# A change to a kernel

A Trainium2 kernel in raw Bass. Each change is traced through the code before it is run; then its result is given, and at the end why.

## The inputs

From the reference program:

~~~python
D_MODEL = 1024
BATCH = 1
SEQ = 256
DEPTH = 1
DEC_BATCH = 1
DEC_SEQ = 512
PAST_LEN = 128
GRID_W = 64
D_MIX = D_MODEL
D_ATTN = D_MIX // 2
D_CONV = D_MIX - D_ATTN
HEAD_DIM = 64
N_HEADS = D_ATTN // HEAD_DIM
NA_ROWS_MAX = 8
NA_COLS = 16
CONV_WIDTH = 31
N_GROUPS = 4
EXPERTS_PER_GROUP = 8
N_EXPERTS = N_GROUPS * EXPERTS_PER_GROUP
TOP_K = 2
D_EXPERT = D_MODEL // 2
MOE_BLOCK = 128
EPS = 1e-6
D_IN = 3 * D_ATTN + 2 * D_CONV
kernel_name = 'hymba_natten_conformer_hmoe_encoder'
_drawn_inputs = setup_inputs
def setup_inputs(seed: int = 0) -> dict:
    key = jax.random.key(seed)
    ks = jax.random.split(key, 24)
    f32 = jnp.float32
    nrm = lambda k, s, sc: jax.random.normal(k, s, f32) * sc
    return {
        'x_prompt': nrm(ks[0], (BATCH, SEQ, D_MODEL), 1.0),
        'x_sample': nrm(ks[1], (DEC_BATCH, DEC_SEQ, D_MODEL), 1.0),
        'norm1_g': 1.0 + nrm(ks[2], (DEPTH, D_MODEL), 0.02),
        'w_in': nrm(ks[3], (DEPTH, D_MODEL, D_IN), D_MODEL ** -0.5),
        'rpb': nrm(ks[4], (DEPTH, N_HEADS, 2 * NA_ROWS_MAX - 1, 2 * NA_COLS - 1), 0.1),
        'attn_out_g': 1.0 + nrm(ks[5], (DEPTH, D_ATTN), 0.02),
        'conv_w': nrm(ks[6], (DEPTH, CONV_WIDTH, D_CONV), CONV_WIDTH ** -0.5),
        'conv_b': nrm(ks[7], (DEPTH, D_CONV), 0.02),
        'conv_ln_g': 1.0 + nrm(ks[8], (DEPTH, D_CONV), 0.02),
        'conv_ln_b': nrm(ks[9], (DEPTH, D_CONV), 0.02),
        'conv_out_g': 1.0 + nrm(ks[10], (DEPTH, D_CONV), 0.02),
        'w_out': nrm(ks[11], (DEPTH, D_MIX, D_MODEL), D_MIX ** -0.5),
        'norm2_g': 1.0 + nrm(ks[12], (DEPTH, D_MODEL), 0.02),
        'w_group': nrm(ks[13], (DEPTH, D_MODEL, N_GROUPS), D_MODEL ** -0.5),
        'b_group': nrm(ks[14], (DEPTH, N_GROUPS), 0.01),
        'w_expert': nrm(ks[15], (DEPTH, N_GROUPS, D_MODEL, EXPERTS_PER_GROUP), D_MODEL ** -0.5),
        'b_expert': nrm(ks[16], (DEPTH, N_GROUPS, EXPERTS_PER_GROUP), 0.01),
        'w_e_gate': nrm(ks[17], (DEPTH, N_EXPERTS, D_MODEL, D_EXPERT), D_MODEL ** -0.5),
        'w_e_up': nrm(ks[18], (DEPTH, N_EXPERTS, D_MODEL, D_EXPERT), D_MODEL ** -0.5),
        'w_e_down': nrm(ks[19], (DEPTH, N_EXPERTS, D_EXPERT, D_MODEL), D_EXPERT ** -0.5),
        'final_g': 1.0 + nrm(ks[20], (D_MODEL,), 0.02),
    }
def setup_inputs(seed=0):
    import zlib
    import numpy as np
    out = dict(_drawn_inputs(seed))
    spreads = {}
    factors = {'conv_ln_g': 2.76,
     'conv_out_g': 2.671,
     'b_group': 15.766,
     'b_expert': 15.764,
     'final_g': 8.711,
     'attn_out_g': 4.898,
     'conv_ln_b': 5.516,
     'norm2_g': 3.916}
    for name, (base, spread) in spreads.items():
        noise = np.random.default_rng([zlib.crc32(name.encode()), seed]).standard_normal(out[name].shape)
        drawn = base * np.exp(spread * noise) if base else spread * noise
        out[name] = __import__('jax').numpy.asarray(drawn.astype(out[name].dtype))
    for name, factor in factors.items():
        out[name] = (out[name] * factor).astype(out[name].dtype)
    return out
~~~

## The kernel

This version passes the check below. Parts that the changes do not touch are left out, as marked.

~~~python
from contextlib import ExitStack
import numpy as np
import concourse.bass as bass
from concourse import mybir
ALU = mybir.AluOpType
ACT = mybir.ActivationFunctionType
F32 = mybir.dt.float32
F32R = mybir.dt.float32r
I32 = mybir.dt.int32
U32 = mybir.dt.uint32
AX = mybir.AxisListType
P = 128
# ... lines 13 to 127 left out
    work, before = {}, {}
    def add(name, after, cost=None):
        work[name] = (COST[name[0]] if cost is None else cost, {d for d in after if d is not None})
    def in_line(name, after, cost=None, line=None):
        key = line or name[0]
        add(name, list(after) + [before.get(key)], cost)
        before[key] = name
# ... lines 135 to 228 left out
        after = [("wlo", n)]
# ... lines 230 to 263 left out
    for name, (_, after) in work.items():
# ... lines 265 to 321 left out
def encoder(nc, x_prompt, x_sample, norm1, w_in, rpb, vectors, w_out, norm2, router_w, router_b,
# ... lines 323 to 333 left out
    with ExitStack() as ctx:
        def sb(name, shape, dt=F32):
            return ctx.enter_context(nc.sbuf_tensor(name, shape, dt))
        def sem(name):
            return ctx.enter_context(nc.semaphore(name))
# ... lines 339 to 466 left out
        before = hots[:, 0:SLOTS8 * E]
# ... lines 468 to 494 left out
        first_token, odd, odd_of = (t8[:].rearrange("p t e -> p (t e)")[:, 2 * NT * i:2 * NT * (i + 1)].rearrange("p (e t) -> p e t", e=2)
                                    for i in range(3))
        odd_of = odd_of.bitcast(U32)
        def summed(t):
            if t < RESIDENT:
                return ps[:, SPREAD_BANK:SPREAD_BANK + QS, t * QD:(t + 1) * QD]
            return ps[:, LATE_BANK[t]:LATE_BANK[t] + 2, :].rearrange("p a b -> p (a b)")
        def like_sums(a, t):
            return a.rearrange("p (s d) -> p s d", s=QS) if t < RESIDENT else a
        def roots_by(t):
            return BY_POWER + 2 * (t + 1 - BY_POWER)
        late_hot = junk[:, 0:T].rearrange("p (t n) -> p t n", t=NT)
        row_tokens = sb("row_tokens", [P, NB]); late_token = sb("late_token", [P, 1]); late_over = sb("late_over", [P, 1])
        late_at = sb("late_at", [P, NT])
        o = (NT + 2) * D - 2 * NB
        nobody = next_of_block(NB)
        idx = next_of_block(NB).bitcast(U32)
        odd_quarter = sb("odd_quarter", [P, 1])
        late_scales = sb("late_scales", [P, 2, 2])
        o = AFTER_BLOCKS
        late_rows = next_of_block(2 * QD)
        root_of = rf[:]
        row_idx, second = nobody[:].bitcast(U32), spare[:, QD:QD + NB]
        quarter_of = sb("quarter_of", [P, 1])
        third_tokens, third_sums = sb("third_tokens", [P, 2 * NT]), sb("third_sums", [P, 1])
        idx_of = [sb(f"idx_of{q}", [P, 1], U32) for q in range(2)]
        to_of = [sb(f"to_of{q}", [P, 1], U32) for q in range(2)]
        row_scales = once[:, QD:QD + (2 + RESIDENT) * NB].rearrange("p (i b) -> p i b", i=2 + RESIDENT)
        key_first, rank_at = sb("key_first", [P, E])[:], row_tokens[:, 0:E]
        scales_of = [sb(f"scales_of{q}", [P, 2 + RESIDENT]) for q in range(2)]
        even = sb("even", [1, MAXPAIRS]); cnt2 = sb("cnt2", [1, 2])
        table = sb("table", [1, 4 * E + 3], I32)
        ps = ctx.enter_context(nc.psum_tensor("ps", [P, 8, 512], F32))
        tile_in = [sem(f"tile_in{t}") for t in range(NT)]
        vec_in, small_in, norms_in = sem("vec_in"), sem("small_in"), sem("norms_in")
        n1_in, n1_spread = sem("n1_in"), sem("n1_spread")
        win_in = [sem(f"win_in{b}") for b in range(2)]
        wout_in = [sem(f"wout_in{b}") for b in range(2)]
        hi_done, split_done = sem("hi_done"), sem("split_done")
        hhi_done = sem("hhi_done")
        strip_out, raw_in = sem("strip_out"), [sem(f"raw_in{b}") for b in range(4)]
        consts = sem("consts")
        sq1, root1, xs_ready, xps, h_ready = sem("sq1"), sem("root1"), sem("xs_ready"), sem("xps"), sem("h_ready")
        win_done = sem("win_done")
        copy_done = sem("copy_done")
        sig_ready, z_done, conv_done = sem("sig_ready"), sem("z_done"), sem("conv_done")
        bias_ready, zero_out, ssc_ready = sem("bias_ready"), sem("zero_out"), sem("ssc_ready")
        s_done, neg_done, exp_done, pt_done, ptc_done, o_done, rinv_ready, inverse_done, attn_done = (
            sem("s_done"), sem("neg_done"), sem("exp_done"), sem("pt_done"), sem("ptc_done"), sem("o_done"),
            sem("rinv_ready"), sem("inverse_done"), sem("attn_done"))
        vout_done, asq_done, ssa_ps = sem("vout_done"), sem("asq_done"), sem("ssa_ps")
        dch = sem("dch")
        fir_done = sem("fir_done")
        pch = sem("pch")
        mean_done, xc_done, xsq_done, var_done, ssl_ready, rootl, rows_done, zn_done, silu_done = (
            sem("mean_done"), sem("xc_done"), sem("xsq_done"), sem("var_done"), sem("ssl_ready"), sem("rootl"),
            sem("rows_done"), sem("zn_done"), sem("silu_done"))
        asq_added, xsq_added, csq_added = sem("asq_added"), sem("xsq_added"), sem("csq_added")
        csq_done, ssc_done, ssa_done, rootc, roota = (
            sem("csq_done"), sem("ssc_done"), sem("ssa_done"), sem("rootc"), sem("roota"))
        ahi_done, a_done, chi_done, c_done = sem("ahi_done"), sem("a_done"), sem("chi_done"), sem("c_done")
        ohi_done, osplit_done = sem("ohi_done"), sem("osplit_done")
        wout_done, x2_done = sem("wout_done"), sem("x2_done")
        sq2, root2, h2_ready, x2t_done, x2t_ready, lg_done = (
            sem("sq2"), sem("root2"), sem("h2_ready"), sem("x2t_done"), sem("x2t_ready"), sem("lg_done"))
        part_done, part_copied = sem("part_done"), sem("part_copied")
        gd_ready, ge_ready, order_ready, order_ps, table_ready = (
            sem("gd_ready"), sem("ge_ready"), sem("order_ready"), sem("order_ps"),
            sem("table_ready"))
        h2_out, onehot_ready, idx_ps, idx_ready, idx_copied = (
            sem("h2_out"), sem("onehot_ready"), sem("idx_ps"), sem("idx_ready"), sem("idx_copied"))
        gate_in = [[sem(f"gate_in{s}{q}") for q in range(2)] for s in range(SLOTS)]
        up_in = [[sem(f"up_in{s}{q}") for q in range(2)] for s in range(SLOTS)]
        dn_in = [[sem(f"dn_in{s}{q}") for q in range(2)] for s in range(SLOTS)]
        lent_in = [sem(f"lent_in{b}") for b in range(2)]
        xb_turned, xt_ready, y_done, y_evac = sem("xb_turned"), sem("xt_ready"), sem("y_done"), sem("y_evac")
        xb_in, y_out = ([sem(f"{what}{q}") for q in range(2)] for what in ("xb_in", "y_out"))
        to_copied, gates_ps, gate_copied = (
            sem("to_copied"), sem("gates_ps"), sem("gate_copied"))
        xb_kept = sem("xb_kept")
        spread_in, hot_ready, spread_done = sem("spread_in"), sem("hot_ready"), sem("spread_done")
        gu_done, hb_ready, ht_ready = sem("gu_done"), sem("hb_ready"), sem("ht_ready")
        sg_ready = [sem(f"sg_ready{h}") for h in range(2)]
        pool_passed, gu_half = sem("pool_passed"), sem("gu_half")
        xf_done, first_in = sem("xf_done"), [sem(f"first_in{t}") for t in range(RESIDENT, NT)]
        base_ready = sem("base_ready")
        tokens_out, late_copied, late_ready, late_y, late_done = (
            sem("tokens_out"), sem("late_copied"), sem("late_ready"), sem("late_y"), sem("late_done"))
        mean_ready = sem("mean_ready")
        sqf, rootf, fin_done, out_done = sem("sqf"), sem("rootf"), sem("fin_done"), sem("out_done")
        block = ctx.enter_context(nc.Block())
        def columns(g):
            return g // 2, (slice(LS, T) if g % 2 else slice(0, LS)), (LP if g % 2 else LS)
        def fp32(a):
            return a.bitcast(F32)
        def split_of(run):
            return w_early if run in EARLY_RUNS else w_split
        def by_row(a, t):
            return a.rearrange("p (c r) -> p r c", r=RS if t < NTS else RP)
        def in_rows(a, t):
            return a.rearrange("p (r c) -> p r c", r=RS if t < NTS else RP)
        def logits(pe, t):
            pe.wait_ge(x2t_ready, t + 1)
            if t == 0:
                pe.wait_ge(h2_ready, 1)
            before = [b for b in range(t) if PARTS_BANK[b] == PARTS_BANK[t]]
            if before:
                pe.wait_ge(part_copied, 2 * before[-1] + 2)
            for k in range(KD):
                half = slice(64 * (k % 2), 64 * (k % 2) + NR)
                mm = pe.matmul(ps[half, PARTS_BANK[t], 0:P], wr[:, k, :], x2T[:, t % 2, k, :], start=(k < 2), stop=(k >= KD - 2))
            mm.then_inc(part_done, 1)
        def logits_by_token(pe, t):
            pe.wait_ge(part_copied, 2 * t + 2)
            pe.matmul(ps[:, LOGITS_BANK[t], t * NR:(t + 1) * NR], parts_T[:, t % 2, :], both_halves, start=True, stop=True).then_inc(lg_done, 1)
        @block.sync
        def _(sp):
            def load_win(run):
                if run >= 2:
                    sp.wait_ge(split_done, run - 1)
                col = run_column(run)
                sp.dma_start(w_raw[:, run % 2], w_in[0, :, col:col + P].rearrange("(k p) n -> p k n", p=P)
                             ).then_inc(win_in[run % 2], 16)
            for t in range(NT):
                sp.dma_start(x[:, t, :], rows_of(x_prompt, x_sample, t)).then_inc(tile_in[t], 16)
                if t == NTS - 1:
                    load_win(0)
            load_win(1)
            sp.dma_start(vec[:], vectors).then_inc(vec_in, 16)
            load_win(2)
            load_win(3)
            sp.dma_start(wr[:], router_w.rearrange("p (k n) -> p k n", k=KD)).then_inc(small_in, 16)
            sp.dma_start(n2_column[:], bass.AP(norm2.tensor, 0, [[1, P], [P, KD]]), allow_slow_non_contiguous=True).then_inc(small_in, 16)
            sp.dma_start(br[:], bass.AP(router_b.tensor, 0, [[0, P], [1, NR]])).then_inc(small_in, 16)
            sp.dma_start(n2_T[:], bass.AP(norm2.tensor, 0, [[KD, P], [1, KD]])).then_inc(small_in, 16)
            def load_raw(h):
                for v, (R, nq, q0, k0, nk) in enumerate(VARIANTS):
                    src = bass.AP(strips.tensor, h * STRIPS + STRIP_AT[v] + (R - 1) * nk,
                                  [[STRIP_ROWS[v] * nk, nq], [-nk, R], [1, R * nk]])
                    sp.dma_start(bias[:, h % 4, v, :], src).then_inc(raw_in[h % 4], 16)
            def load_w_out(n):
                freed, count = ((split_done, RUNS), (win_done, len(GROUP_AT)), (osplit_done, 2), (osplit_done, 1))[n]
                sp.wait_ge(freed, count)
                part, cols = n // 2, slice(n % 2 * OUT_COLS, (n % 2 + 1) * OUT_COLS)
                sp.dma_start(wo_raw[W_OUT_FROM[n]], w_out[0, (1 - part) * DA:(2 - part) * DA, cols].rearrange(
                    "(k p) n -> p k n", p=P)).then_inc(wout_in[W_OUT_FROM[n]], 16)
            def load_x(t):
                sp.dma_start(x[:, t, :], rows_of(x_prompt, x_sample, t)).then_inc(tile_in[t], 16)
            for what, *a in ORDER:
                if what == "load" and a[0] >= 4:
                    load_win(*a)
                elif what == "raws":
                    sp.wait_ge(strip_out, 16 * H * NV)
                    sp.wait_ge(xs_ready, NT)
                elif what == "rawl":
                    h, = a
                    if h >= 4:
                        sp.wait_ge(neg_done, 2 * NT * (h // 2 - 1))
                    load_raw(h)
                elif what == "wload":
                    load_w_out(*a)
                elif what == "xload":
                    n, = a
                    sp.wait_ge(s_done, 2 * (ASLOTS - NT * (1 - n)))
                    for t in X_BACK[4 * n:4 * (n + 1)]:
                        load_x(t)
            def in_order(s):
                for q in range(2):
                    ks = slice(q * KD // 2, (q + 1) * KD // 2)
                    yield gate_in[s][q], gate_w[s], w_gate, ks
                    yield up_in[s][q], up_w[s], w_up, ks
                for q in range(2):
                    yield dn_in[s][q], down_w[s], w_down, slice(q * KF // 2, (q + 1) * KF // 2)
            def weights_of(e, w, ks):
                return w[0, bass.ds(e, 1)].rearrange("e (p k) d -> p (e k) d", p=P)[:, ks, :]
            def load(e, landed, to, w, ks):
                sp.dma_start(to[:, ks, :], weights_of(e, w, ks)).then_inc(landed, 16)
            def load_some(e, s, first, end):
                for l in list(in_order(s))[first:end]:
                    load(e, *l)
            def expert_at(place):
                return sp.value_load(table[0:1, bass.ds(place + (3 * E + 2), 1)], min_val=0, max_val=E - 1)
            def end_of(place):
                return sp.value_load(table[0:1, bass.ds(place + 2 * E, 1)], min_val=1, max_val=MAXB)
            def load_expert(i, s):
                place = SLOTS * i + s
                e = expert_at(place)
                end = end_of(place - SLOTS)
                sp.wait_ge(gu_half, end)
                load_some(e, s, 0, 2)
                sp.wait_ge(gu_done, end)
                load_some(e, s, 2, 4)
                sp.wait_ge(y_done, end)
                load_some(e, s, 4, 6)
            sp.wait_ge(a_done, PAIRS)
            sp.wait_ge(ssa_done, 1)
            load_some(2, 2, 0, 4)
            pieces = [list(in_order(s)) for s in range(2)]
            early = [pieces[0][0:3], [pieces[1][1], pieces[1][3]]]
            sp.wait_ge(osplit_done, OUT_CHUNKS - 1)
            sp.wait_ge(wout_done, NT * OUT_CHUNKS // 2)
            for l in early[0]:
                load(0, *l)
            sp.wait_ge(osplit_done, OUT_CHUNKS)
            for l in early[1]:
                load(1, *l)
            def multiplied(n, t):
                sp.wait_ge(wout_done, OUT.index((n, t)) + 1)
            def store_h(t):
                sp.wait_ge(h2_ready, t + 1)
                sp.dma_start(h_whole[t * P:(t + 1) * P, :], h2[:, t, :]).then_inc(h2_out, 16)
            multiplied(OUT_CHUNKS - 1, 1)
            load(0, *pieces[0][3])
            store_h(0)
            store_h(1)
            multiplied(OUT_CHUNKS - 1, 3)
            load(0, *pieces[0][4])
            store_h(2)
            store_h(3)
            multiplied(OUT_CHUNKS - 2, NT - 1)
            for l in pieces[1][4:6]:
                load(1, *l)
            sp.wait_ge(h2_out, 16 * ON_SYNC)
            load_some(2, 2, 4, 6)
            multiplied(OUT_CHUNKS - 1, NT - 1)
            for t in range(ON_SYNC, NT):
                store_h(t)
            load(1, *pieces[1][0])
            load(0, *pieces[0][5])
            def load_lent(b):
                sp.wait_ge(sq2, 2 * b + 2)
                sp.wait_ge(h2_ready, 2 * b + 2)
                sp.wait_ge(x2t_done, 2 * b + 2)
                _, _, w, ks = pieces[0][b]
                sp.dma_start(lent[:, b], weights_of(SLOTS, w, ks)).then_inc(lent_in[b // 2], 16)
            sp.wait_ge(pool_passed, 1)
            load(1, *pieces[1][2])
            load_lent(0)
            sp.wait_ge(pool_passed, 2)
            load_lent(1)
            load_lent(2)
            sp.wait_ge(table_ready, 2)
            ahead, end = expert_at(2 * SLOTS), end_of(0)
            sp.wait_ge(gu_half, end)
            load_some(ahead, 0, 0, 2)
            sp.wait_ge(gu_done, end)
            load_some(SLOTS, 0, 3, 4)
            load_some(ahead, 0, 2, 3)
            sp.wait_ge(y_done, end)
            load_some(SLOTS, 0, 4, 6)
            for s in range(1, SLOTS):
                load_expert(1, s)
            ahead, end = expert_at(2 * SLOTS), end_of(SLOTS)
            sp.wait_ge(gu_done, end)
            load_some(ahead, 0, 3, 4)
            sp.wait_ge(y_done, end)
            load_some(ahead, 0, 5, 6)
            load_some(ahead, 0, 4, 5)
            for s in range(1, SLOTS):
                load_expert(2, s)
            with sp.Fori(3, E // SLOTS) as i:
                for s in range(SLOTS):
                    load_expert(i, s)
            for place in range(E // SLOTS * SLOTS, E):
                load_expert(place // SLOTS, place % SLOTS)
            sp.wait_ge(gates_ps, 1)
            sp.dma_start(fin_g, bass.AP(final_g.tensor, 0, [[0, P], [1, D]])).then_inc(norms_in, 16)
            sp.wait_ge(table_ready, 3)
            pairs = sp.value_load(table[0:1, 3 * E:3 * E + 1], min_val=(E - 7) // 2, max_val=MAXPAIRS)
            rest = sp.value_load(table[0:1, 3 * E + 1:3 * E + 2], min_val=2, max_val=3)
            sp.wait_ge(y_out[1], 16 * (pairs + 2))
            sp.wait_ge(y_out[0], 16 * (pairs + rest + 2))
            for t in range(RESIDENT, NT):
                for j in range(2):
                    landed = tile_in[t] if j else first_in[t - RESIDENT]
                    sp.dma_start(taken_at[t][:, j, :], results_whole[j * T + t * P:j * T + (t + 1) * P, :]).then_inc(landed, 16)
            for t in range(NT):
                sp.wait_ge(fin_done, t + 1)
                sp.dma_start(rows_of(y_prompt, y_sample, t), taken_at[t][:, 0, :]).then_inc(out_done, 16)
            sp.wait_ge(out_done, 16 * NT)
        @block.gpsimd
        def _(pool):
            n_link = [0]
            def link(ins):
                n_link[0] += 1
                ins.then_inc(pch, 1)
                pool.wait_ge(pch, n_link[0])
            link(nc.gpsimd.memset(ident[:], 0.0))
            link(nc.gpsimd.memset(tri[:], 0.0))
            nc.gpsimd.memset(half_neg[:], -0.5).then_inc(consts, 1)
            nc.gpsimd.affine_select(out=ident[:], in_=ident[:], compare_op=ALU.not_equal, fill=1.0, base=0,
                                    pattern=[[-1, P]], channel_multiplier=1).then_inc(consts, 1)
            nc.gpsimd.affine_select(out=tri[:], in_=tri[:], compare_op=ALU.is_ge, fill=1.0, base=0,
                                    pattern=[[-1, P]], channel_multiplier=1).then_inc(consts, 1)
            nc.gpsimd.memset(ones[:], 1.0).then_inc(consts, 1)
            nc.gpsimd.iota(w8[:], [[-1, EG]], base=EG, channel_multiplier=0,
                           allow_small_or_imprecise_dtypes=True).then_inc(consts, 1)
            nc.gpsimd.iota(w4[:], [[-1, G]], base=G, channel_multiplier=0,
                           allow_small_or_imprecise_dtypes=True).then_inc(consts, 1)
            link(nc.gpsimd.iota(thr[:], [[BLK, MAXN]], base=0, channel_multiplier=0, allow_small_or_imprecise_dtypes=True))
            nc.gpsimd.memset(thr[:, 0:1], -1.0).then_inc(consts, 1)
            link(nc.gpsimd.memset(again[:], 1.0))
            nc.gpsimd.memset(again[:].rearrange("p (e t) -> p e t", t=SLOTS8)[:, :, 0:1], 0.0).then_inc(consts, 1)
            nc.gpsimd.iota(even[:], [[2, MAXPAIRS]], base=8, channel_multiplier=0,
                           allow_small_or_imprecise_dtypes=True).then_inc(consts, 1)
            nc.gpsimd.iota(lane[:], [[1, P]], base=0, channel_multiplier=0,
                           allow_small_or_imprecise_dtypes=True).then_inc(consts, 1)
            nc.gpsimd.iota(block_row[:], [[BLK, NB]], base=0, channel_multiplier=0,
                           allow_small_or_imprecise_dtypes=True).then_inc(consts, 1)
            nc.gpsimd.iota(token[:], [[QS * P, 2 * NT]], base=QS, channel_multiplier=QS,
                           allow_small_or_imprecise_dtypes=True).then_inc(consts, 1)
            nc.gpsimd.iota(tile_at[:], [[P, NT]], base=1, channel_multiplier=0,
                           allow_small_or_imprecise_dtypes=True).then_inc(consts, 1)
            nc.gpsimd.memset(onesr[:], 1.0).then_inc(consts, 1)
            link(nc.gpsimd.iota(key_first, [[-1, E]], base=0, channel_multiplier=0, allow_small_or_imprecise_dtypes=True))
            nc.gpsimd.iota(key_first[:, 0:AT_ONCE], [[-BLK * MAXB, AT_ONCE]], base=-BLK * MAXB, channel_multiplier=0,
                           allow_small_or_imprecise_dtypes=True).then_inc(consts, 1)
            for (first, end, step), rank, by in PLACES:
                nc.gpsimd.iota(rank_at[:, first:end:step], [[by, len(range(first, end, step))]], base=rank, channel_multiplier=0,
                               allow_small_or_imprecise_dtypes=True).then_inc(consts, 1)
            nc.gpsimd.memset(ends[:, 0:1], 0.0).then_inc(consts, 1)
            def root(out, in_, scale, ready, n):
                link(nc.gpsimd.tensor_scalar(out, in_, scale, EPS, ALU.mult, ALU.add))
                nc.gpsimd.tensor_tensor(out, out, half_neg[:, 0:n], ALU.pow).then_inc(ready, 1)
            pool.wait_ge(consts, 1)
            for t in range(NT):
                pool.wait_ge(sq1, t + 1)
                root(r1[:, t:t + 1], ss1[:, t:t + 1], 1.0 / D, root1, 1)
            link(nc.gpsimd.memset(mask[:], 0.0))
            for v, (R, nq, q0, k0, nk) in enumerate(VARIANTS):
                n = min(nk, 48 - k0)
                lo = mask[:, v, :].rearrange("p (r c) -> p r c", r=R)[:, :, 0:n]
                link(nc.gpsimd.affine_select(out=lo, in_=lo, compare_op=ALU.is_ge, fill=NEG,
                                             base=R * (k0 - q0 + 8) + R - 1, pattern=[[0, R], [R, n]],
                                             channel_multiplier=-1))
                s = max(0, 16 - k0)
                hi = mask[:, v, :].rearrange("p (r c) -> p r c", r=R)[:, :, s:]
                nc.gpsimd.affine_select(out=hi, in_=hi, compare_op=ALU.is_ge, fill=NEG,
                                        base=R * (q0 - k0 + 7 - s), pattern=[[0, R], [-R, nk - s]],
                                        channel_multiplier=1).then_inc(consts, 1)
            def zero_rows(n, group):
                pool.wait_ge(win_done, group + 1)
                pool.dma_start(results_whole[P * ZEROED[n]:P * (ZEROED[n] + 1), :], spare[:]).then_inc(zero_out, 16)
            pool.wait_ge(xs_ready, NT)
            for what, *a in ORDER:
                if what == "win" and a[2] == parts_of(*a[:2]) - 1 and tuple(a[:2]) in ZERO_AFTER:
                    zero_rows(ZERO_AFTER[tuple(a[:2])], GROUP_AT[tuple(a[:2])])
                elif what == "roota":
                    pool.wait_ge(ssa_done, 1)
                    root(ra[:], ssa[:], 1.0 / DA, roota, NT)
                elif what == "rootl":
                    pool.wait_ge(ssl_ready, 1)
                    root(rl[:], ssl[:], 1.0 / DA, rootl, NT)
                elif what == "rootc":
                    pool.wait_ge(ssc_ready, 1)
                    root(rc[:], ssc[:], 1.0 / DA, rootc, NT)
                elif what == "root2":
                    t, = a
                    pool.wait_ge(sq2, t + 1)
                    root(r2[:, t:t + 1], ss2[:, t:t + 1], 1.0 / D, root2, 1)
            def load_rows(b, q):
                nc.gpsimd.tensor_copy(idx_of[q][:], row_idx[:, bass.ds(b, 1)]).then_inc(idx_copied, 1)
                pool.wait_ge(idx_copied, b - 2)
                pool.sem_inc(pool_passed, 1)
                fetch(q)
            def fetch(q):
                pool.indirect_dma_start(
                    out=xb2[q], out_offset=None, in_=h_rows,
                    in_offset=bass.IndirectOffsetOnAxis(ap=idx_of[q][:], axis=0),
                    bounds_check=QS * T - 1, oob_is_err=False).then_inc(xb_in[q], 16)
            def scales_column(b, q):
                nc.gpsimd.tensor_copy(scales_of[q][:].unsqueeze(2), row_scales[:, :, bass.ds(b, 1)]).then_inc(gate_copied, 1)
            def copy_targets(b, q):
                nc.gpsimd.tensor_copy(to_of[q][:], idx[:, bass.ds(b, 1)]).then_inc(to_copied, 1)
            def store_rows(b, q, following=None, copied=False):
                pool.wait_ge(y_evac, b + 2)
                pool.sem_inc(pool_passed, 1)
                if following is not None:
                    scales_column(following, q)
                if not copied:
                    copy_targets(b, q)
                pool.wait_ge(to_copied, b + 1)
                pool.sem_inc(pool_passed, 1)
                pool.indirect_dma_start(
                    out=results, out_offset=bass.IndirectOffsetOnAxis(ap=to_of[q][:], axis=0), in_=yb2[q], in_offset=None,
# ... lines 880 to 889 stand in the diff
            pool.wait_ge(idx_ready, 3)
            fetch(0)
            pool.wait_ge(idx_ready, 6)
            pool.wait_ge(tokens_out, 4)
            for q in range(2):
                scales_column(q, q)
            pool.wait_ge(base_ready, 2)
            load_rows(3, 1)
            pool.wait_ge(table_ready, 3)
            pairs = pool.value_load(table[0:1, 3 * E:3 * E + 1], min_val=(E - 7) // 2, max_val=MAXPAIRS)
            rest = pool.value_load(table[0:1, 3 * E + 1:3 * E + 2], min_val=2, max_val=3)
            with pool.Fori(0, pairs) as i:
                for q in range(2):
                    store_rows(2 * i + q, q, 2 * i + (q + 2))
                    pool.wait_ge(base_ready, 2 * i + (q + 3))
                    load_rows(2 * i + (q + 4), q)
            store_rows(2 * pairs, 0, 2 * pairs + 2)
            pool.wait_ge(base_ready, 2 * pairs + 3)
            load_rows(2 * pairs + 4, 0)
            store_rows(2 * pairs + 1, 1, 2 * pairs + 3)
            store_rows(2 * pairs + 2, 0, 2 * pairs + 4)
            pool.wait_ge(xb_kept, 2)
            load_rows(2 * pairs + 5, 0)
            store_rows(2 * pairs + 3, 1)
            with pool.Fori(1, rest) as j:
                pool.wait_ge(xb_kept, j + 2)
                load_rows(2 * pairs + j + 5, 0)
                store_rows(2 * pairs + j + 3, 0, 2 * pairs + j + 4)
            scales_column(2 * pairs + rest + 4, 1)
            pool.wait_ge(tokens_out, 5)
            pool.wait_ge(xb_in[0], 16 * (pairs + rest) + 48)
            pool.sem_inc(pool_passed, 1)
            nc.gpsimd.tensor_copy(late_token[:], row_tokens[:, bass.ds(2 * pairs + rest + 4, 1)]).then_inc(late_copied, 1)
            pool.wait_ge(y_out[0], 16 * (pairs + rest + 1))
            pool.sem_inc(pool_passed, 1)
            copy_targets(2 * pairs + rest + 3, 0)
            store_rows(2 * pairs + rest + 3, 0, None, True)
            pool.wait_ge(gate_copied, 2 * pairs + rest + 5)
            pool.sem_inc(pool_passed, 1)
            pool.wait_ge(y_out[1], 16 * (pairs + 2))
            pool.wait_ge(y_out[0], 16 * (pairs + rest + 2))
            pool.sem_inc(pool_passed, 1)
            pool.wait_ge(late_copied, 1)
            for t in range(BY_POWER):
                pool.wait_ge(mean_ready, t + 1)
                nc.gpsimd.tensor_tensor(rf[:, t:t + 1], rf[:, t:t + 1], half_neg[:, 0:1], ALU.pow).then_inc(rootf, 1)
        @block.tensor
        def _(pe):
            pe.wait_ge(consts, CONSTS)
            def turn_h(t):
                pe.wait_ge(xs_ready, t + 1)
                if t >= 3:
                    pe.wait_ge(h_ready, t - 2)
                for k in range(KD):
                    mm = pe.transpose(ps[:, 2 + 2 * (t % 3) + k // 4, (k % 4) * P:(k % 4 + 1) * P],
                                      xs[:, t % 2, k * P:(k + 1) * P], ident[:])
                mm.then_inc(xps, 1)
            def stay_busy(products, bank=7):
                for _ in range(products):
                    pe.matmul(ps[:, bank, 0:P], ident[:], lane[:], start=True, stop=True)
            pe.wait_ge(n1_in, 16)
            for half in range(2):
                mm = pe.matmul(ps[:, half, :], ones[0:1, :], n1[0:1, half * 512:(half + 1) * 512], start=True, stop=True)
            mm.then_inc(n1_spread, 1)
            stay_busy(18)
            for t in range(NTS):
                turn_h(t)
                if t < 2:
                    stay_busy(4)
            def win(c, g, q):
                kind, i = CHUNKS[c]
                n, parts = GROUP_AT[c, g], parts_of(c, g)
                if q == 0:
                    pe.wait_ge(split_done, 2 * c + 2 if kind == "v" else 2 * c + g // 2 + 1)
                    if c == 0 and g == 1:
                        pe.wait_ge(h_ready, NT)
                    if n >= 2:
                        who, count = TAKEN_OUT[n - 2]
                        pe.wait_ge({"z": z_done, "sig": sig_ready, "copy": copy_done}[who], count)
                if n == 0:
# ... lines 970 to 1222 left out
            def gate_up(gate, up, q):
# ... lines 1224 to 1232 left out
                mm.then_inc(gu_done if q else gu_half, 1)
# ... lines 1234 to 1333 left out
        def _(act):
# ... lines 1335 to 1537 left out
            act.wait_ge(idx_ready, 5)
# ... lines 1539 to 1573 left out
        def _(dve):
# ... lines 1575 to 1884 left out
            def rows_of_block(b, row):
# ... lines 1886 to 1888 left out
                V.scalar_tensor_tensor(idx_of[b % 2][:], late_over[:], quarter_of[:], tokens, ALU.add, ALU.add).then_inc(idx_ready, 1)
# ... lines 1890 to 2010 left out
            V.scalar_tensor_tensor(idx[:], nobody[:], quarter_of[:], ps[:, 3, NB:2 * NB], ALU.add, ALU.add).then_inc(idx_ready, 1)
            dve.wait_ge(idx_ready, 4)
            V.scalar_tensor_tensor(row_idx, second, quarter_of[:], ps[:, 3, NB:2 * NB], ALU.add, ALU.add).then_inc(idx_ready, 1)
            link(V.tensor_scalar(row_scales[:, 2], row_scales[:, 2], 1.0 / QS, -1.0, ALU.mult, ALU.add))
            V.tensor_scalar(row_scales[:, 3], row_scales[:, 2], float(-P), None, ALU.add).then_inc(idx_ready, 1)
# ... lines 2016 to 2074 left out
            link(V.tensor_scalar(late_over[:], late_token[:], float(QS * T), float(-QS * T), ALU.is_gt, ALU.mult))
            link(V.tensor_tensor(late_token[:], late_token[:], late_over[:], ALU.add))
            link(V.tensor_scalar(late_token[:], late_token[:], 1.0 / QS, None, ALU.mult))
            link(V.tensor_tensor(late_at[:], late_token[:].to_broadcast([P, NT]), tile_at[:], ALU.subtract))
# ... lines 2079 to 2146 left out
~~~

## The check

Each version is built for the chip and then run in the instruction-level simulator with its race detector on. The run must end, and the outputs must be finite and agree with the reference within bounds. A version can fail by a data race, a semaphore race, a deadlock, NaN or inf, wrong values, a read of memory that it has not written, or a refusal by the build. The simulator fills memory that was never written with NaN and refuses most reads of bytes that still belong to an earlier tile. The race detector takes semaphore waits and drains, with what follows from them, as order. Queue order serves between TensorE's matmuls and transposes, except in the row-tile case below; on another engine it does not order a compute instruction's write after an earlier compute instruction's read, whatever the distance. It also counts as data races, when nothing orders them, two engines on one PSUM bank and 32-partition quadrant, reads included; two matmuls from different row tiles of one tiling mode into one bank and quadrant; and two Pool instructions in which different Q7 cores both read or both write the same 16 partitions, the cores being counted from each operand's start partition. A wait on an engine's compute instruction covers its earlier compute instructions. Most reads of SBUF or PSUM bytes last written under another tensor's name are refused, padding included.

## Change 1, to the kernel above

~~~diff
--- before.py
+++ after.py
@@ -880,10 +880,12 @@
                     bounds_check=2 * QS * T - 1, oob_is_err=False).then_inc(y_out[q], 16)
             pool.wait_ge(zero_out, 16 * ZERO_TILES)
             pool.wait_ge(h2_out, 16 * NT)
-            for q in range(2):
-                pool.wait_ge(idx_ready, q + 1)
-                fetch(q)
-                pool.sem_inc(pool_passed, 1)
+            pool.wait_ge(idx_ready, 1)
+            fetch(0)
+            nc.gpsimd.memset(late_token[:], 0.0).then_inc(pool_passed, 1)
+            pool.wait_ge(idx_ready, 2)
+            fetch(1)
+            pool.sem_inc(pool_passed, 1)
             pool.wait_ge(xb_kept, 1)
             nc.gpsimd.memset(row_at, 0.0).then_inc(hot_ready, 1)
             nc.gpsimd.memset(spread_rows, 0.0).then_inc(spread_in, 1)
~~~

### Trace

1. The diff has one hunk, on the Pool stream. The loop over `q` is unrolled. For `q = 0`, `pool.sem_inc(pool_passed, 1)` is replaced by `nc.gpsimd.memset(late_token[:], 0.0).then_inc(pool_passed, 1)`. For `q = 1` the lines are the same as before. It touches the semaphore `pool_passed`, the buffer `late_token` (`[P, 1]`, fp32, SBUF), and the waits on `idx_ready` at 1 and 2. No wait is removed: `idx_ready >= 1` stands before `fetch(0)` and `idx_ready >= 2` before `fetch(1)`.

2. Legality of the new operand. `late_token = sb("late_token", [P, 1])` is an SBUF tensor of 128 partitions starting at partition 0, and GpSimd `memset` writes SBUF. No space is added. The build has nothing to refuse here.

3. Increments of `pool_passed`, in Pool program order. First: the memset, an engine increment that fires on completion. Second: `pool.sem_inc(pool_passed, 1)` after `fetch(1)`, a sequencer increment. The next printed one is in `load_rows(3, 1)`, after `pool.wait_ge(idx_copied, b - 2)` with `b - 2 = 1`. The totals are unchanged, so every threshold is still reached and no deadlock follows from the count.

4. Waits on `pool_passed` in the printed code are both on the sync stream: `sp.wait_ge(pool_passed, 1)` before `load(1, *pieces[1][2])` and `load_lent(0)`, then `sp.wait_ge(pool_passed, 2)` before `load_lent(1)` and `load_lent(2)`. Before the change the two increments came from the same sequencer in turn, so value 1 always meant the first and value 2 the second.

5. Can two different increments now meet the wait at 1? Between the memset and the second increment stand only `pool.wait_ge(idx_ready, 2)` and `fetch(1)`. `idx_ready` is raised by the vector engine in `rows_of_block`: `V.scalar_tensor_tensor(idx_of[b % 2][:], ...).then_inc(idx_ready, 1)`, for `b = 0` and `b = 1`. The Trainium skill, "PSUM — Partial Sum Buffer", states that a sequencer-only instruction waits only until earlier instructions are dispatched, not completed, so its increment can fire while the earlier engine instruction is in flight. `sem_inc` is such an instruction.

6. Does `fetch(1)` hold the sequencer until the memset completes? It is an `indirect_dma_start` whose completion raises `xb_in[1]`; no wait on the memset's increment precedes it and no drain follows it. The Trainium skill, "GPSIMD Engine Reference", states that completion of a Pool instruction gates only what waits on its semaphore and does not hold back the next Pool instruction. So `fetch(1)` gives no completion order either.

7. Does `idx_ready >= 2` follow from the memset? It would if the vector engine waited on `pool_passed` before `rows_of_block(1, ...)`. Those lines are left out; the printed ones show no such wait. On the printed code two schedules exist. In one, the memset completes (value 1), then `sem_inc` (value 2). In the other, `idx_ready` is already 2, `sem_inc` fires first (value 1), and the memset completes afterwards (value 2). `sp.wait_ge(pool_passed, 1)` is met by the memset in one and by `sem_inc` in the other: a wait that different increments can meet.

8. The wait at 2. The third increment follows `pool.wait_ge(idx_copied, 1)`, a wait on a later Pool `tensor_copy`, which covers the memset. Value 2 therefore always needs both of the first two increments, and that wait stays unambiguous.

9. Data accesses to `late_token`. The later Pool write `nc.gpsimd.tensor_copy(late_token[:], row_tokens[:, ...]).then_inc(late_copied, 1)` comes after many waits on later Pool instructions (`idx_copied`, `to_copied`), which cover the memset. The vector lines at 2075 to 2078 read and rewrite it; their wait on `late_copied` is left out, but the values they need come from that copy, which overwrites the zeros. Whether `late_token` serves as scratch in `rows_of_block` (as `late_over` does) is in left-out lines; the printed line reads `late_over`, `quarter_of` and `tokens` only.

10. Neighbours on Pool. The next engine instructions are `memset(row_at, 0.0)` and `memset(spread_rows, 0.0)` after `pool.wait_ge(xb_kept, 1)`, with no printed wait on the new memset. Their shapes and start partitions are left out, so a Q7-core conflict cannot be tested. The preceding `fetch(0)` reads `idx_of[0]`, a different tensor.

11. Ranking. The ambiguity of step 7 depends only on the absence of an order between the memset's completion and `sem_inc`, and it arises at the first wait on `pool_passed`, before any later access. A data race on `late_token` is only possible through unseen lines. The forecast is a semaphore race at `sp.wait_ge(pool_passed, 1)`.

Verdict before the run: it fails with a semaphore race (chance of passing: 12 in 100).

### Result

The version failed with a semaphore race.

~~~text
SemaphoreRace: Pool (I-862) increments semaphore 235:pool_passed from 1 to 2 and is not ordered after SP (I-203)'s wait for it >= 1, which can be met by Pool (I-857) (incremented it to 1) and also by this update: on hardware the wait may pass after either.
~~~

## Trying a fix

Steps 5 to 7 found this fault: I-857 is the `late_token` memset, I-862 the `sem_inc` after `fetch(1)`, and I-203 the sync stream's wait for `pool_passed >= 1`. A repair must order I-862 after the memset's completion; a Pool wait just before it does so.

~~~diff
--- before.py
+++ after.py
@@ -886,4 +886,5 @@
             pool.wait_ge(idx_ready, 2)
             fetch(1)
+            pool.wait_ge(pool_passed, 1)
             pool.sem_inc(pool_passed, 1)
             pool.wait_ge(xb_kept, 1)
~~~

The Pool wait can be met only by the memset, because every other increment of `pool_passed` follows it in the Pool stream. The `sem_inc` is then ordered after the increment that the sync wait counted. The totals stay, and the memset needs nothing later, so no deadlock arises. The wait also orders the memset before `memset(row_at, 0.0)`. The remaining risk is a left-out vector line that uses `late_token` as scratch; the printed lines show none. Chance of passing: 87 in 100.

The patched version passed the check.

The run confirms the order: with `pool.wait_ge(pool_passed, 1)` ahead of the `sem_inc`, no race is reported; it was not run on a chip. The sentence "A repair must order I-862 after the memset's completion" is too strict: giving the memset's increment a semaphore of its own for SP to wait on, with SP's next count of `pool_passed` lowered by one, would also meet the rule. The patch cures the fault and keeps the whole change. It gives up the overlap of the memset with Pool's instructions after the new wait. "every other increment" holds for the printed lines; for the left-out ones it is an assumption. The printed code shows no second place to mend.

## Why change 1 failed

The checker's rule decides: an increment that a `>=` wait did not count but that could also meet it must be ordered after that wait or after the increments that it counted. Before the change, two `sem_inc` in program order on one sequencer kept it. Only the checker likely objects: both increments follow `fetch(0)` and the waits before it, SP's loads that follow do not name `late_token`, and a count of 2 still needs both.

The trace in hindsight. Step 7 decided it, built on steps 5 and 6, and all three hold. Step 7 rested on left-out vector lines having no wait on `pool_passed` before `rows_of_block` raises `idx_ready` to 2; the message bears that out. In step 9 the use of `late_token` as scratch was open; the patched version keeps the memset and no data race on it is reported. The Q7-core conflict of step 10 stays open: the patched version makes Pool wait for the memset before `memset(row_at, 0.0)`, so its run does not test that pair unordered.

To carry over. When a sequencer `sem_inc` is replaced by `then_inc` on an engine instruction, check whether a later `sem_inc` on the same semaphore can fire before that instruction completes. A wait between them helps only if it orders the `sem_inc` after that completion or after the wait at the intermediate count, and `pool.wait_ge(idx_ready, 2)` did neither. If nothing orders the `sem_inc` after that completion, nor after the wait at the intermediate count, that wait has two possible sources.
